# A change to a kernel

A Trainium2 kernel in raw Bass. Each change is traced through the code before it is run; then its result is given, and at the end why.

## The inputs

From the reference program:

~~~python
D_MODEL = 1024
BATCH = 1
SEQ = 256
DEPTH = 2
CHUNK = 64
EPS = 1e-6
N_A = DEPTH // 2
N_B = DEPTH - N_A
A_CHUNK = 128
A_DFF = 2 * D_MODEL
A_GROUPS = 8
A_GROUP_DIM = A_DFF // A_GROUPS
B_HEADS = 16
B_HEAD_DIM = D_MODEL // B_HEADS
N_LEFT_CHUNKS = 8
BAND = (N_LEFT_CHUNKS + 1) * CHUNK
MAX_REL = 256
ATTN_SCALE = B_HEAD_DIM ** -0.5
NEG_INF = -1e30
FFN_HIDDEN = -(-8 * D_MODEL // (3 * 256)) * 256
CONV_CH = D_MODEL // 4
CONV_WIDTH = 31
MOBA_HEADS = 4
MOBA_HEAD_DIM = D_MODEL // 16
MOBA_WIDTH = MOBA_HEADS * MOBA_HEAD_DIM
MOBA_BLOCK = 256
MOBA_TOPK = 3
MOBA_Q_CHUNK = 64
GLA_HEADS = 4
GLA_WIDTH = D_MODEL // 2
GLA_DV = GLA_WIDTH // GLA_HEADS
GLA_DK = GLA_DV // 2
GLA_GATE_RANK = 16
GLA_TAU = 16.0
GLA_CHUNK = 32
MIX_WIDTH = CONV_CH + MOBA_WIDTH + GLA_WIDTH
D_FF = 2816
FFN_CONV_WIDTH = 3
NORM_EPS = 1e-6
NEG_INF_2 = -1e30
COL_A = 2 * CONV_CH
COL_B = 3 * MOBA_WIDTH
COL_C_Q = GLA_HEADS * GLA_DK
COL_C_K = GLA_HEADS * GLA_DK
COL_C_V = GLA_WIDTH
def setup_inputs(seed=0):
    out = dict(first_inputs(seed))
    for name, value in second_inputs(seed + 1).items():
        if name != "x":
            out[name + "_2"] = value
    return out
def setup_inputs(seed=0):
    import zlib
    import numpy as np
    out = dict(_drawn_inputs(seed))
    spreads = {}
    factors = {'a_sgu_norm': 4.077,
     'kv_norm': 6.094,
     'b_norm': 8.0,
     'b_rel_bias': 3.802,
     'conv_b_2': 2.864,
     'conv_ln_b_2': 6.536,
     'ffn_conv_b_2': 3.083}
    for name, (base, spread) in spreads.items():
        noise = np.random.default_rng([zlib.crc32(name.encode()), seed]).standard_normal(out[name].shape)
        drawn = base * np.exp(spread * noise) if base else spread * noise
        out[name] = __import__('jax').numpy.asarray(drawn.astype(out[name].dtype))
    for name, factor in factors.items():
        out[name] = (out[name] * factor).astype(out[name].dtype)
    return out
~~~

## The kernel

This version passes the check below. Parts that the changes do not touch are left out, as marked.

~~~python
from contextlib import ExitStack
import numpy as np
import concourse.bass as bass
from concourse import mybir
P = 128
F32 = mybir.dt.float32
F32R = mybir.dt.float32r
U32 = mybir.dt.uint32
ALU = mybir.AluOpType
ACT = mybir.ActivationFunctionType
AX = mybir.AxisListType
D = 1024
SEQ = 256
M = SEQ // P
KT = D // P
# ... lines 16 to 20 left out
HEADS, DH = 16, 64
# ... lines 22 to 28 left out
RANK = 16
TAU = 16.0
EPS, LN_EPS = 1e-6, 1e-5
SLOTS = 4
UNIT = 2048
# ... lines 34 to 37 left out
U_KVQ = U_DOWN0 + CTF
U_WO = U_KVQ + 12
# ... lines 40 to 47 left out
C_IN, C_GLU0, C_KVQ = 0, 8, 8 + CTF
# ... lines 49 to 51 left out
def two_blocks_kernel(nc, x_in, stream, cols, bs_col, ws_t, gs_row, fin_row, fin2_row, rel_rows, ffn_cw,
                      conv_w, conv_ln, moba_g, gla_g, gate_w, gate_b, gate_in, out):
    ctx = ExitStack()
    with ctx:
        def sem(name):
            return ctx.enter_context(nc.semaphore(name))
        base = 16512
        def at(name, shape, offset, dt=F32):
            return nc.alloc_sbuf_tensor_at(name, [P] + shape, dt, offset=base + 4 * offset)
# ... lines 61 to 64 left out
        o_yh = o_xl + KT * SEQ
        o_yl = o_yh + 22 * SEQ
        o_sc = o_yl + 22 * SEQ
# ... lines 68 to 70 left out
        whi = at("whi", [SLOTS, UNIT], o_hi, F32R)
        wlo = at("wlo", [SLOTS, UNIT], o_lo, F32R)
        x = at("x", [M, D], o_x)
        xth = at("xth", [KT, SEQ], o_xh, F32R)
        xtl = at("xtl", [KT, SEQ], o_xl, F32R)
        yth = at("yth", [22 * SEQ], o_yh, F32R)
        ytl = at("ytl", [22 * SEQ], o_yl, F32R)
        yth3 = yth[:, :].rearrange("p (k t) -> p k t", t=SEQ)
        ytl3 = ytl[:, :].rearrange("p (k t) -> p k t", t=SEQ)
# ... lines 80 to 85 left out
        ident = const("ident", [P])
        cmask = const("cmask", [2 * P])
        tri = const("tri", [P])
        ones = const("ones", [P])
# ... lines 90 to 97 left out
        stat = const("stat", [320])
# ... lines 99 to 110 left out
        sg = at("sg", [2, M, 256], o_sc)
        yy = at("yy", [2, M, 256], o_sc + 1024)
        us = at("us", [2, M, 512], o_sc)
        cv = at("cv", [2, 4, SEQ], o_sc + 2048)
        pr = at("pr", [2, 2, SEQ], o_sc + 4096)
# ... lines 116 to 124 stand in the diff
        sgc = at("sgc", [M, 256], o_sc + 1088)
        hc = at("hc", [M, 256], o_sc + 1600)
        mqk = at("mqk", [M, 512], o_sc + 1088)
        pt2 = at("pt2", [2, 384], o_sc + 1088)
        gqk = at("gqk", [M, 512], o_sc + 2112)
        sb2 = at("sb2", [2, 384], o_sc + 2112)
# ... lines 131 to 142 left out
        mqT = at("mqT", [2, SEQ], o_sa + 1792)
        mkT = at("mkT", [2, SEQ], o_sa + 2304)
        mv = at("mv", [M, 256], o_sa + 2816)
# ... lines 146 to 154 left out
        mo = at("mo", [M, 256], o_sb + 2688)
        msq = at("msq", [M, 256], o_sc + 6720)
# ... lines 157 to 163 stand in the diff
        x_loaded = [sem(f"x_loaded{m}") for m in range(M)]
        gains_loaded, consts_loaded, consts_made, made = (
            sem(n) for n in ("gains_loaded", "consts_loaded", "consts_made", "made"))
        n_add, n_tr, n_gm, n_hi, n_lo, n_sq, n_ms, n_r = (
            sem("norm_" + n) for n in ("added", "transposed", "gained", "hi", "lo", "squared", "meaned", "rms"))
        q_gm, q_hi, q_lo = sem("qnorm_gained"), sem("qnorm_hi"), sem("qnorm_lo")
        f_row, f_app, f_out = sem("final_row"), sem("final_applied"), sem("out_stored")
        f_ms, f_rt = sem("final_meaned"), sem("final_rms")
        a_ev, a_vsq, a_vsum, a_ms, a_r, a_vn, a_sp, a_spc, a_y, a_tr, a_hi, a_lo = (
# ... lines 173 to 184 stand in the diff
        x_pad, x_sig, x_gated, x_ctr, x_cpad, x_tap = (
            sem("conv_" + n) for n in ("padded", "sigmoid", "gated", "transposed", "kept", "tap"))
        x_ltr, x_bn, x_ag, x_lms, x_lr, x_nrm, x_btr, x_sl = (
            sem("conv_ln_" + n) for n in ("transposed", "stats", "mean", "var", "rstd", "normed", "back", "silu"))
        x_ev = sem("mix_kept")
        x_gT, x_gTc, x_lg, x_z, x_ab, x_ex, x_ln, x_la, x_cs = (
            sem("gla_" + n) for n in ("gate_transposed", "gate_t_kept", "logit", "logit_scaled", "abs", "exp",
# ... lines 192 to 208 left out
        def rms(k, m):
            return stat[:, 2 * k + m:2 * k + m + 1]
        def ssq(k, m, n=1):
            return stat[:, 40 + 2 * k + m:40 + 2 * k + m + n]
        STATS = {0: 0, 1: 1, 2: 2, 3: 3, 4: 5, 5: 6, 6: 7, 7: 8}
        FIN1, FIN2 = 4, 9
        ROUNDS = 10
        def pair_bank(pair, m):
            return acc[(pair % 2) * 2 + m]
# ... lines 218 to 220 left out
        PAIR_KVQ = PAIR_DOWN0
        PAIR_WO = PAIR_KVQ
        PAIR_GLU1 = PAIR_WO
        PAIR_DOWN1 = (PAIR_GLU1 + CTF) % 2
        def pair_mix(l):
# ... lines 226 to 232 stand in the diff
            if m == 0:
                eng.wait_ge(m0_done, ct + 1 + 2 * t)
            else:
                eng.wait_ge(unit_used, u + 4 * t)
# ... lines 237 to 263 left out
        def _(pool):
# ... lines 265 to 302 left out
            pool.wait_ge(n_r, 1)
# ... lines 304 to 306 left out
            pool.tensor_scalar(stat[:, 66:68], stat[:, 64:66], 1.0 / DFF_A, EPS, ALU.mult, ALU.add).then_inc(a_ms, 1)
            pool.wait_ge(a_ms, 1)
# ... lines 309 to 320 stand in the diff
            root(3)
            pool.wait_ge(g_lo, 2 * CTF)
            pool.dma_start(frow[:, :], fin_row.to_broadcast([P, D])).then_inc(f_row, 16)
            final_root(FIN1, 0)
            def head_root(l, i, w):
                pool.wait_ge(x_oss, 2 * l + i + 1)
                pool.tensor_scalar(stat[:, 80 + 8 * i:88 + 8 * i], stat[:, 96 + 8 * i:104 + 8 * i], 1.0 / w, EPS,
                                   ALU.mult, ALU.add).then_inc(x_oms, 1)
# ... lines 329 to 331 left out
            for l in range(2):
# ... lines 333 to 342 left out
                for i in range(POOL_TAPS):
                    dst = ptap if i else cacc2
# ... lines 345 to 364 left out
        def _(act):
            act.dma_start(gcol[:, :, :], cols).then_inc(gains_loaded, 16)
            def hi(U, t=0):
                if U >= TOTAL:
                    return
                s = U % SLOTS
                act.wait_ge(raw_ready[s], 16 * (U // SLOTS + 1) + 16 * t)
                if U >= SLOTS:
                    act.wait_ge(unit_used, U - SLOTS + 1 + 4 * t)
                act.activation(whi[:, s, :], raw[:, s, :], ACT.Copy).then_inc(hi_ready, 1)
# ... lines 375 to 451 left out
            def glu(e, U0, C0, k, pair):
                def silu(j, t=0):
                    for m in range(M):
# ... lines 455 to 457 left out
                        act.activation(sg[:, j % 2, m, :], pair_bank(j + pair, m)[:, 0:256], ACT.Silu,
                                       scale=rms(STATS[k], m)).then_inc(g_silu, 1)
# ... lines 460 to 481 left out
            norm(2)
            hi(U_KVQ + 2)
            hi(U_KVQ + 3)
            for q in range(4):
                m, c = divmod(q, 2)
# ... lines 487 to 506 stand in the diff
                    act.wait_ge(t_pt, h + 1)
                    if i >= 2:
                        act.wait_ge(t_o, h - 1)
                    act.activation(pt[:, i % 2, :], banks[i % 2][:, 0:384], ACT.Copy).then_inc(t_ptc, 1)
                def exp(i):
                    h = h0 + i
                    for m in range(M):
                        act.wait_ge(t_mx, 2 * h + m + 1)
                        w = sb[:, i % 2, 0:P] if m == 0 else sb[:, i % 2, P:3 * P]
                        act.activation(w, w, ACT.Exp, bias=stat[:, s0 + 2 * i + m:s0 + 2 * i + m + 1],
# ... lines 517 to 567 stand in the diff
            glu(1, U_GLU1, C_GLU1, 3, PAIR_GLU1)
            for m in range(M):
                square(FIN1, m, n_add, 4 * 3 + 2 * m + 2)
            norm(4)
            for m in range(M):
                square(5, m, f_app, m + 1)
            for l in range(2):
# ... lines 575 to 583 left out
                for m in range(M):
                    wait_group(act, C0, U0 + 2, m)
                    act.activation(sgc[:, m, :], pair_bank(pair, m)[:, 256:512], ACT.Sigmoid,
                                   scale=rms(r, m)).then_inc(x_sig, 1)
# ... lines 588 to 602 left out
                def keep(j, dst, n=512, func=ACT.Copy, tiles=range(M)):
                    for m in tiles:
                        wait_group(act, C0 + j, U0 + MIX_END[j], m)
                        act.activation(dst[:, m, :], pair_bank(j + pair, m)[:, 0:n], func,
                                       scale=rms(r, m)).then_inc(x_ev, 1)
# ... lines 608 to 622 left out
                act.activation(kdt[:, :, :].rearrange("p m c -> p (m c)"), tb[0][:, :], ACT.Copy).then_inc(x_kdc, 1)
# ... lines 624 to 627 left out
                act.activation(mqT[:, :, :].rearrange("p a t -> p (a t)"), tb[1][:, :], ACT.Copy).then_inc(x_mcp, 1)
                act.wait_ge(x_mtr, 2 * l + 2)
# ... lines 630 to 636 stand in the diff
                    act.activation(og[:, :, :].rearrange("p m (a b d) -> p b (m a) d", b=2, d=DV)[:, b, :, :],
                                   tb[0][:, :].rearrange("p (c d) -> p c d", d=DV), ACT.Copy).then_inc(x_oc, 1)
                o_keep(0)
                h_keep(0)
                hi(U0 + 12)
                act.wait_ge(x_btr, l + 1)
                for a in range(2):
                    act.activation(ycs[:, a, :], tb[3][:, a * SEQ:(a + 1) * SEQ], ACT.Silu, scale=cln[:, l, a, 0:1],
                                   bias=cln[:, l, a, 1:2]).then_inc(x_sl, 1)
# ... lines 646 to 721 left out
        def _(dve):
            def lo(U, t=0):
                if U >= TOTAL:
                    return
                s = U % SLOTS
                dve.wait_ge(hi_ready, U + 1 + 4 * t)
                dve.tensor_tensor(wlo[:, s, :], raw[:, s, :], whi[:, s, :], ALU.subtract).then_inc(lo_ready, 1)
# ... lines 729 to 847 left out
            for q in range(4):
                if q == 0:
                    dve.wait_ge(n_lo, 12)
                gain(q, 7, xg).then_inc(q_gm, 1)
            lo(U_KVQ + 2)
            lo(U_KVQ + 3)
            for q in range(4):
                m, c = divmod(q, 2)
                s = slice(4 * c, 4 * c + 4), slice(m * P, (m + 1) * P)
# ... lines 857 to 867 stand in the diff
                    h = h0 + i
                    dve.wait_ge(t_p, 2 * h + 2)
                    rd = stat[:, s0 + 4 * n + 2 * i:s0 + 4 * n + 2 * i + 2]
                    dve.reciprocal(rd, stat[:, s0 + 2 * n + 2 * i:s0 + 2 * n + 2 * i + 2]).then_inc(t_rd, 1)
                    dve.wait_ge(t_rd, h + 1)
                    dve.wait_ge(t_o, h + 1)
                    dve.tensor_tensor(dst(i), o_banks[i % 2].rearrange("p (m d) -> p m d", d=DH),
                                      rd.unsqueeze(2).to_broadcast([P, M, DH]), ALU.mult).then_inc(t_on, 1)
                def begin(i):
                    h = h0 + i
                    dve.wait_ge(t_s, h + 1)
                    if i >= 2:
                        dve.wait_ge(t_pt, h - 1)
                    b = bias(i)
                    dve.scalar_tensor_tensor(sb[:, i % 2, 0:P], s_banks[i % 2][:, 0:P], scale, b[:, P:2 * P],
                                             ALU.mult, ALU.add)
                    dve.scalar_tensor_tensor(sb[:, i % 2, P:3 * P], s_banks[i % 2][:, P:3 * P], scale, b,
                                             ALU.mult, ALU.add).then_inc(t_sb, 1)
                    dve.wait_ge(t_sb, h + 1)
                    for m, w in enumerate((sb[:, i % 2, 0:P], sb[:, i % 2, P:3 * P])):
# ... lines 888 to 952 stand in the diff
            glu(1, U_GLU1, 3, PAIR_GLU1)
            def apply(r, e, m):
# ... lines 955 to 957 left out
                else:
                    dve.wait_ge(n_r, r + 1)
# ... lines 960 to 975 left out
            for l in range(2):
# ... lines 977 to 1071 left out
                dve.wait_ge(x_pa, (POOL_TAPS - 1) * (l + 1))
                dve.wait_ge(x_tap1, (TAPS - POOL_TAPS + 1) * l + TAPS - POOL_TAPS)
                dve.tensor_tensor(cacc[:, 1, :], cacc[:, 1, :], cacc2[:, :], ALU.add).then_inc(x_tap1, 1)
# ... lines 1075 to 1081 stand in the diff
                    dve.wait_ge(x_ltr, l + 1)
                    dve.bn_stats(bnst[:, m, 0:6], tb[3][:, m * 256:(m + 1) * 256]).then_inc(x_bn, 1)
                    dve.wait_ge(x_bn, 2 * l + m + 1)
                    dve.bn_aggr(mvv[:, m, :], bnst[:, m, 0:6]).then_inc(x_ag, 1)
                dve.wait_ge(x_lr, l + 1)
                for m in range(M):
                    dve.tensor_scalar(cvn[:, m, :], tb[3][:, m * 256:(m + 1) * 256], mvv[:, m, 0:1],
                                      stat[:, 74 + m:75 + m], ALU.subtract, ALU.mult).then_inc(x_nrm, 1)
# ... lines 1090 to 1116 left out
                for m in range(M):
                    s = slice(4, 8), slice(m * P, (m + 1) * P)
                    dve.wait_ge(x_yh, 4 * l + 2 + m)
                    dve.tensor_tensor(ytl3[:, s[0], s[1]], xg[:, 1 + m, :].rearrange("p (k t) -> p k t", t=P),
                                      yth3[:, s[0], s[1]], ALU.subtract).then_inc(x_yl, 1)
                begin(3)
                lo(U0 + 13)
# ... lines 1124 to 1130 stand in the diff
                dve.tensor_reduce(stat[:, 104:112], msq[:, :, :].rearrange("p m (h d) -> p (m h) d", d=DH), AX.X,
                                  ALU.add).then_inc(x_oss, 1)
                lo(U0 + 14)
                dve.wait_ge(x_or, 2 * l + 2)
                m3 = mo[:, :, :].rearrange("p m (h d) -> p (m h) d", d=DH)
                dve.tensor_tensor(m3, m3, stat[:, 120:128].unsqueeze(2).to_broadcast([P, 8, DH]),
                                  ALU.mult).then_inc(x_on, 1)
# ... lines 1138 to 1147 left out
                def taps10(j, t=0):
                    dve.wait_ge(f_t0, CTF * l + j + 1 + 2 * t)
                    for tap, s in ((1, f_t1), (0, f_t2)):
                        back = 2 - tap
                        for a in range(4):
                            src = tb[2 * (j % 2) + a // 2][:, (a % 2) * SEQ:(a % 2 + 1) * SEQ - back]
                            dst = cv[:, j % 2, a, back:SEQ]
# ... lines 1155 to 1198 left out
        def _(pe):
# ... lines 1200 to 1203 left out
            def in_group(o, m, U, t=0, a=xth, b=xtl, norm=None, count=0, mid=None, hooks={}):
                for half in range(2):
                    s = (U + half) % SLOTS
                    if m == 0:
                        pe.wait_ge(lo_ready, U + half + 1 + 4 * t)
                    if norm is not None:
                        pe.wait_ge(norm, count + 2 * m + half + 1)
                    for kk in range(4):
                        kt = 4 * half + kk
                        ts = slice(m * P, (m + 1) * P)
                        ws = slice(512 * kk, 512 * kk + 512)
                        mm = split3(o, a[:, kt, ts], b[:, kt, ts], whi[:, s, ws], wlo[:, s, ws], kt == 0, kt == KT - 1)
                        if kt == 1 and mid is not None:
                            mid()
                        if kt in hooks:
                            hooks[kt]()
                    if m == 1 and half == 0:
                        mm.then_inc(unit_used, 1)
                mm.then_inc(m0_done if m == 0 else unit_used, 1)
            def turn(o, i, n=P):
                return pe.transpose(o, i, ident[0:n, 0:n])
# ... lines 1225 to 1260 left out
            def last_turn(k):
                return lambda: norm_turn(k, 3, n_add, 4 * (k - 1) + 4)
# ... lines 1263 to 1306 left out
            def glu(e, U0, k, pair):
# ... lines 1308 to 1316 left out
                def step(j, t=0):
                    for m in range(M):
                        if j >= 2:
                            pe.wait_ge(g_mul, 2 * CTF * e + 2 * (j - 2) + m + 1 + 4 * t)
                        in_group(pair_bank(j + pair, m)[:, :], m, U0 + 2 * j, t, norm=n_lo if j == 0 else None,
                                 count=4 * k, mid=last_turn(k) if j == 0 and m == 0 else None)
# ... lines 1323 to 1330 left out
            def glu_ready(e):
# ... lines 1332 to 1334 left out
                    else:
                        pe.wait_ge(g_lo, CTF * e + j + 1)
# ... lines 1337 to 1361 stand in the diff
                    if i >= 2:
                        pe.wait_ge(t_on if shared else t_sb, h - 1)
                    p, c = slice(DH * (i % 2), DH * (i % 2) + DH), i // 2
                    pe.matmul(s_banks[i % 2][:, 0:P], q[p, c, 0:P], kk[p, c, 0:P], start=True, stop=True)
                    pe.matmul(s_banks[i % 2][:, P:3 * P], q[p, c, P:2 * P], kk[p, c, :], start=True,
                              stop=True).then_inc(t_s, 1)
                def p_turn(i):
                    h = h0 + i
                    pe.wait_ge(t_p, 2 * h + 2)
                    if i >= 2 or (i and p_banks[0] is p_banks[1]):
                        pe.wait_ge(t_ptc, h if p_banks[0] is p_banks[1] else h - 1)
                    for n3 in range(3):
                        mm = turn(p_banks[i % 2][:, n3 * P:(n3 + 1) * P], sb[:, i % 2, n3 * P:(n3 + 1) * P])
                    mm.then_inc(t_pt, 1)
                def pv(i):
                    h = h0 + i
                    pe.wait_ge(t_ptc, h + 1)
                    if i >= 2:
                        pe.wait_ge(t_on, h - 1)
                    o = o_banks[i % 2]
                    pe.matmul(o[:, 0:DH], pt[:, i % 2, 0:P], v(0, i), start=True, stop=True)
                    pe.matmul(o[:, DH:2 * DH], pt[:, i % 2, P:2 * P], v(0, i), start=True, stop=False)
# ... lines 1384 to 1443 stand in the diff
                norm_turn(4, q, f_app, 1)
            for l in range(2):
                U0, k = gu(l), 4 + 2 * l
                pair = pair_mix(l)
                def step(j, m0={}, m1={}, end=None):
                    for m in range(M):
# ... lines 1450 to 1454 left out
                        in_group(pair_bank(j + pair, m)[:, :], m, U0 + MIX_END[j] - 2, norm=n_lo if j == 0 else None,
                                 count=4 * k, mid=last_turn(k) if j == 0 and m == 0 and l else None,
                                 hooks=m1 if m else m0)
# ... lines 1458 to 1464 left out
                for kt in range(KT):
                    ws = slice(RANK * kt, RANK * kt + RANK)
# ... lines 1467 to 1567 left out
                def y_turn(m):
                    pe.wait_ge(x_on2, 2 * l + m + 1)
                    if m:
                        pe.wait_ge(x_yg, 3 * l + 1)
                    for i in range(4):
                        mm = turn(tb[0][:, i * P:(i + 1) * P], og[:, m, i * P:(i + 1) * P])
                    mm.then_inc(x_ytr, 1)
                def mo_turn():
                    pe.wait_ge(x_on, l + 1)
                    pe.wait_ge(x_yg, 3 * l + 2)
                    for a in range(2):
# ... lines 1579 to 1585 stand in the diff
                        for f, a in parts:
                            f(*a)
                    return run
                step(1, m0={1: conv_turn, 3: logits})
                step(2, m0={5: cumsum}, m1={1: qk_turn})
                step(3, m0={5: kd_turn}, end=all_of((gla_scores, (0,)), (gla_scores, (1,))),
                     m1={5: lambda: state_inc(0)})
# ... lines 1593 to 1595 left out
                for m in range(M):
                    pe.wait_ge(x_ev, 10 * l + 2 + m + 1)
                    for kt in range(KT):
                        ts, ws = slice(m * P, (m + 1) * P), slice(256 * kt, 256 * kt + 256)
# ... lines 1600 to 1662 left out
def _in_units(w, parts):
    units = []
    for cols in parts:
        block = np.concatenate([w[:, a:a + n] for a, n in cols], axis=1).reshape(KT, P, -1)
        if block.shape[2] == 512:
            for half in range(2):
                units.append(block[4 * half:4 * half + 4].transpose(1, 0, 2).reshape(P, UNIT))
        else:
            units.append(block.transpose(1, 0, 2).reshape(P, UNIT))
    return units
# ... lines 1673 to 1679 left out
def kernel(x, a_norm, a_w_in, a_sgu_norm, a_w_spatial, a_b_spatial, a_w_out, kv_norm, w_kv, b_norm, b_w_q,
# ... lines 1681 to 1684 left out
    from concourse.bass_utils import run_bass_kernel_spmd
    A = np.asarray
# ... lines 1687 to 1695 stand in the diff
    for l in range(2):
        w_out = _out_units(A(w_out_2)[l])
        units += _in_units(A(w_in_2)[l], mix) + [w_out[i] for i in MIX_ORDER]
        units += _in_units(A(ffn_w_up_2)[l], _gate_up(CTF)) + _out_units(A(ffn_w_down_2)[l])
    assert len(units) == TOTAL
# ... lines 1701 to 1709 left out
        "cols": _tiles(np.stack(gains)),
# ... lines 1711 to 1735 left out
~~~

## The check

Each version is built for the chip and then run in the instruction-level simulator with its race detector on. The run must end, and the outputs must be finite and agree with the reference within bounds. A version can fail by a data race, a semaphore race, a deadlock, NaN or inf, wrong values, a read of memory that it has not written, or a refusal by the build. The simulator fills memory that was never written with NaN and refuses most reads of bytes that still belong to an earlier tile.

## Change 1, to the kernel above

~~~diff
--- before.py
+++ after.py
@@ -116,9 +116,10 @@
         kT = at("kT", [KT, SEQ], o_sc)
         qT = at("qT", [KT, SEQ], o_sc + 2048)
         vt = at("vt", [M, D], o_sc + 4096)
-        st = at("st", [M, 512], o_yh + 16 * SEQ)
-        sb1 = at("sb1", [2, 384], o_sc + 6144)
-        pt1 = at("pt1", [2, 384], o_sc + 6912)
+        sb1 = at("sb1", [2, 2, 384], o_sc + 6144)
+        pt1 = at("pt1", [6 * P], o_yh + 16 * SEQ)
+        krow = at("krow", [SEQ], o_yh + 16 * SEQ + 6 * P)
+        kdiag = at("kdiag", [M, P], o_yl + 16 * SEQ)
         rb = at("rb", [2, 2, SEQ], o_sc + 7680)
         hpad = at("hpad", [2, TAPS - 1 + SEQ], o_sc)
         cacc = at("cacc", [2, SEQ], o_sc + 576)
@@ -157,7 +158,9 @@
         ptap = at("ptap", [SEQ], o_sc + 8768)
         cacc2 = at("cacc2", [SEQ], o_sb + 3200)
         acc = [ctx.enter_context(nc.psum_tensor(f"acc{i}", [P, 512], F32)) for i in range(4)]
-        tb = [ctx.enter_context(nc.psum_tensor(f"tb{i}", [P, 512], F32)) for i in range(4)]
+        tb01 = ctx.enter_context(nc.psum_tensor("tb01", [P, 2, 512], F32))
+        tb = [tb01[:, 0, :], tb01[:, 1, :]]
+        tb += [ctx.enter_context(nc.psum_tensor(f"tb{i}", [P, 512], F32)) for i in (2, 3)]
         raw_ready = [sem(f"raw_ready{i}") for i in range(SLOTS)]
         hi_ready, lo_ready, unit_used = sem("hi_ready"), sem("lo_ready"), sem("unit_used")
         m0_done, out_group = sem("m0_done"), sem("out_group")
@@ -173,12 +176,16 @@
             sem("gmlp_" + n) for n in ("act", "v_squared", "v_summed", "v_meaned", "v_rms", "v_normed", "spatial",
                                        "spatial_kept", "gated", "transposed", "hi", "lo"))
         g_silu, g_mul, g_tr, g_hi, g_lo = (sem("glu_" + n) for n in ("silu", "gated", "transposed", "hi", "lo"))
-        k_ev, k_tr, k_cp = (sem("kvq_" + n) for n in ("kept", "transposed", "copied"))
+        v_ev, q_ev, k_cp, k_dg, k_row, k_rc = (
+            sem("kvq_" + n) for n in ("v_kept", "q_kept", "k_scaled", "rms_diagonal", "rms_row", "rms_row_kept"))
+        s_s, s_sb, s_mx, s_p, s_rd, s_nm, s_pt, s_ptc, s_o = (
+            sem("pair_" + n) for n in ("scores", "biased", "max", "exp", "denominator", "p_normed", "p_transposed",
+                                       "p_kept", "pv"))
         rb_ld, rb_ok = sem("relbias_loaded"), sem("relbias_masked")
         t_s, t_sb, t_mx, t_p, t_rd, t_pt, t_ptc, t_o, t_on = (
             sem("attn_" + n) for n in ("scores", "biased", "max", "exp", "denominator", "p_transposed", "p_kept",
                                        "pv", "normed"))
-        w_tr, w_hi, w_lo = (sem("attn_out_" + n) for n in ("transposed", "hi", "lo"))
+        w_hi, w_lo = (sem("attn_out_" + n) for n in ("hi", "lo"))
         f_ev, f_tr, f_t0, f_t1, f_t2, f_si, f_pr, f_hi, f_lo = (
             sem("ffn_" + n) for n in ("kept", "transposed", "tap2", "tap1", "tap0", "silu", "product", "hi", "lo"))
         x_ld, x_gh, x_gl = sem("gate_loaded"), sem("gate_hi"), sem("gate_lo")
@@ -226,7 +233,6 @@
             return (PAIR_DOWN1 + l) % 2
         def pair_fdown(l):
             return (pair_mix(l) + CTF) % 2
-        KQ_BANK = [(tb[0], tb[1]), (tb[2], tb[3]), (tb[3], tb[3]), (tb[0], tb[1])]
         def out_bank(pair, m, c):
             return acc[((m + pair) % 2) * 2 + c]
         def wait_group(eng, ct, u, m, t=0):
@@ -309,12 +315,17 @@
             pool.tensor_tensor(stat[:, 68:70], stat[:, 66:68], mhalf[:, 0:2], ALU.pow).then_inc(a_r, 1)
             root(1)
             root(2)
+            pool.wait_ge(n_r, STATS[2] + 1)
+            for m in range(M):
+                pool.tensor_scalar(kdiag[:, m, :], ident[:, :], rms(STATS[2], m), None, ALU.mult).then_inc(k_dg, 1)
+            pool.tensor_scalar(stat[:, 20:22], stat[:, 2 * STATS[2]:2 * STATS[2] + 2], float(DH) ** -0.5, None,
+                               ALU.mult).then_inc(k_dg, 1)
             for c in range(HEADS // 2):
                 if c == 0:
                     pool.wait_ge(q_lo, 4)
                     pool.wait_ge(n_sq, 2 * 2 + 2)
                 if c >= 2:
-                    pool.wait_ge(t_sb, 2 * (c - 2) + 2)
+                    pool.wait_ge(s_sb, c - 1)
                 pool.dma_start(rb[:, c % 2, :, :], rel_rows[:, 2 * c:2 * c + 2, :]).then_inc(rb_ld, 16)
                 pool.wait_ge(rb_ld, 16 * (c + 1))
                 pool.memset(rb[0:CHUNK, c % 2, :, P + CHUNK:2 * P], NEG).then_inc(rb_ok, 1)
@@ -487,20 +498,35 @@
                 act.wait_ge(q_gm, q + 1)
                 act.activation(yth3[:, 4 * c:4 * c + 4, m * P:(m + 1) * P],
                                xg[:, q, :].rearrange("p (k t) -> p k t", t=P), ACT.Copy).then_inc(q_hi, 1)
-            def kvq_keep(j):
-                for m in range(M):
-                    wait_group(act, C_KVQ + j, U_KVQ + 2 * j + 2, m)
-                    if j == 0 and m == 0:
-                        act.wait_ge(n_r, STATS[2] + 1)
-                        act.wait_ge(q_lo, 4)
-                    if j % 3 == 1:
-                        o = vt[:, m, 512 * (j // 3):512 * (j // 3) + 512]
-                    else:
-                        i = (0, 0, 1, 2, 0, 3)[j]
-                        if i:
-                            act.wait_ge(k_tr, 2 * (i - 1) + m + 1)
-                        o = st[:, m, :]
-                    act.activation(o, pair_bank(j + PAIR_KVQ, m)[:, :], ACT.Copy, scale=rms(STATS[2], m)).then_inc(k_ev, 1)
+            def v_keep(c):
+                m, j = c % 2, 5 * (c // 2)
+                wait_group(act, C_KVQ + j, U_KVQ + 2 * j + 2, m)
+                act.activation(vt[:, m, 512 * (c // 2):512 * (c // 2) + 512], pair_bank(j + PAIR_KVQ, m)[:, :], ACT.Copy,
+                               scale=rms(STATS[2], m)).then_inc(v_ev, 1)
+            def q_keep(c):
+                b, j = c % 2, 2 + 2 * (c // 2)
+                wait_group(act, C_KVQ + j, U_KVQ + 2 * j + 2, b)
+                act.activation(qT[:, 2 * c:2 * c + 2, :].rearrange("p f t -> p (f t)"), pair_bank(j + PAIR_KVQ, b)[:, :],
+                               ACT.Copy).then_inc(q_ev, 1)
+            def row_keep():
+                act.wait_ge(k_row, 1)
+                act.activation(krow[:, :], tb[3][:, 0:SEQ], ACT.Copy).then_inc(k_rc, 1)
+            def pair_exp(p):
+                for m in range(M):
+                    act.wait_ge(s_mx, 2 * p + m + 1)
+                    for h in range(2):
+                        w = sb1[:, p % 2, h, 0:P] if m == 0 else sb1[:, p % 2, h, P:3 * P]
+                        i = 4 * p + 2 * m + h
+                        act.activation(w, w, ACT.Exp, bias=stat[:, 136 + i:137 + i],
+                                       accum_out=stat[:, 168 + i:169 + i]).then_inc(s_p, 1)
+            def pair_keep(p):
+                act.wait_ge(s_pt, 2 * p + 1)
+                act.activation(pt1[:, 0:512], tb[2][:, :], ACT.Copy).then_inc(s_ptc, 1)
+                act.wait_ge(s_pt, 2 * p + 2)
+                act.activation(pt1[:, 512:768], tb[3][:, 0:SEQ], ACT.Copy).then_inc(s_ptc, 1)
+            def y_hi(p):
+                act.wait_ge(s_o, p + 1)
+                act.activation(yth3[:, 8 + p, :], tb[3][:, SEQ:2 * SEQ], ACT.Copy).then_inc(w_hi, 1)
             def heads(h0, n, sb, pt, s0, banks):
                 def keep(i):
                     h = h0 + i
@@ -517,51 +543,52 @@
                                        accum_out=stat[:, s0 + 2 * n + 2 * i + m:s0 + 2 * n + 2 * i + m + 1]
                                        ).then_inc(t_p, 1)
                 return exp, keep
-            def y_hi(b):
-                act.wait_ge(w_tr, b + 1)
-                m, c = b % 2, b // 2
-                act.activation(yth3[:, 8 + 4 * c:12 + 4 * c, m * P:(m + 1) * P],
-                               tb[2 + m][:, :].rearrange("p (k t) -> p k t", t=P), ACT.Copy).then_inc(w_hi, 1)
-            h_exp, h_keep = heads(0, HEADS, sb1, pt1, 136, [tb[2], tb[2]])
-            for j in range(1, 4):
-                kvq_keep(j - 1)
-                hi(U_KVQ + 2 * j + 2)
-                hi(U_KVQ + 2 * j + 3)
-            h_exp(0)
-            h_keep(0)
-            h_exp(1)
-            kvq_keep(3)
+            act.wait_ge(n_r, STATS[2] + 1)
+            v_keep(0)
+            hi(U_KVQ + 4)
+            v_keep(1)
+            hi(U_KVQ + 5)
+            row_keep()
+            hi(U_KVQ + 6)
+            hi(U_KVQ + 7)
+            hi(U_KVQ + 8)
+            q_keep(0)
+            q_keep(1)
+            hi(U_KVQ + 9)
+            pair_exp(0)
             hi(U_KVQ + 10)
-            h_keep(1)
-            h_exp(2)
-            h_keep(2)
-            h_exp(3)
+            pair_keep(0)
+            pair_exp(1)
+            y_hi(0)
             hi(U_KVQ + 11)
-            h_keep(3)
-            h_exp(4)
-            h_keep(4)
-            h_exp(5)
-            kvq_keep(4)
-            h_keep(5)
-            h_exp(6)
+            pair_keep(1)
+            pair_exp(2)
+            y_hi(1)
             hi(U_KVQ + 12)
-            h_keep(6)
-            h_exp(7)
+            pair_keep(2)
+            pair_exp(3)
+            q_keep(2)
+            y_hi(2)
+            q_keep(3)
             hi(U_KVQ + 13)
-            h_keep(7)
-            kvq_keep(5)
-            y_hi(0)
-            y_hi(1)
-            for i in range(8, HEADS):
-                if i > 8:
-                    h_keep(i - 1)
-                h_exp(i)
-                if i == 8:
-                    hi(U_WO + 2)
-            h_keep(HEADS - 1)
-            y_hi(2)
+            pair_keep(3)
+            pair_exp(4)
             y_hi(3)
+            v_keep(2)
+            pair_keep(4)
+            pair_exp(5)
+            y_hi(4)
+            v_keep(3)
+            hi(U_WO + 2)
+            pair_keep(5)
+            pair_exp(6)
+            y_hi(5)
+            pair_keep(6)
+            pair_exp(7)
             hi(U_WO + 3)
+            y_hi(6)
+            pair_keep(7)
+            y_hi(7)
             hi(U_WO + 4)
             hi(U_WO + 5)
             norm(3)
@@ -630,7 +657,7 @@
                 act.activation(mkT[:, :, :].rearrange("p a t -> p (a t)"), tb[2][:, :], ACT.Copy).then_inc(x_mcp, 1)
                 keep(4, mv, 256)
                 hi(U0 + 11)
-                h_exp, h_keep = heads(HEADS + 4 * l, 4, sb2, pt2, 232 + 24 * l, [tb[1], tb[1]])
+                h_exp, h_keep = heads(4 * l, 4, sb2, pt2, 232 + 24 * l, [tb[1], tb[1]])
                 h_exp(0)
                 def o_keep(b):
                     act.wait_ge(x_o, 2 * l + b + 1)
@@ -857,11 +884,39 @@
                 dve.wait_ge(q_hi, q + 1)
                 dve.tensor_tensor(ytl3[:, s[0], s[1]], xg[:, q, :].rearrange("p (k t) -> p k t", t=P),
                                   yth3[:, s[0], s[1]], ALU.subtract).then_inc(q_lo, 1)
-            def kq_copy(i, m):
-                dst, c = (qT, kT)[i % 2 == 0], i // 2
-                dve.wait_ge(k_tr, 2 * i + m + 1)
-                dve.tensor_copy(dst[:, 4 * c:4 * c + 4, m * P:(m + 1) * P],
-                                KQ_BANK[i][m][:, :].rearrange("p (k t) -> p k t", t=P)).then_inc(k_cp, 1)
+            def k_scale(c):
+                b, j = c % 2, 1 + 2 * (c // 2)
+                wait_group(dve, C_KVQ + j, U_KVQ + 2 * j + 2, b)
+                dve.tensor_tensor(kT[:, 2 * c:2 * c + 2, :], pair_bank(j + PAIR_KVQ, b)[:, :].rearrange("p (f t) -> p f t", t=SEQ),
+                                  krow[:, :].unsqueeze(1).to_broadcast([P, 2, SEQ]), ALU.mult).then_inc(k_cp, 1)
+            def pair_begin(p):
+                dve.wait_ge(s_s, p + 1)
+                dve.wait_ge(rb_ok, p + 1)
+                if p >= 2:
+                    dve.wait_ge(s_pt, 2 * (p - 1))
+                w, b = sb1[:, p % 2, :, :], rb[:, p % 2, :, :]
+                dve.scalar_tensor_tensor(w[:, :, 0:P], tb01[:, :, 0:P], stat[:, 20:21], b[:, :, P:2 * P], ALU.mult,
+                                         ALU.add)
+                dve.scalar_tensor_tensor(w[:, :, P:3 * P], tb01[:, :, P:3 * P], stat[:, 21:22], b, ALU.mult,
+                                         ALU.add).then_inc(s_sb, 1)
+                dve.wait_ge(s_sb, p + 1)
+                for m, cols in enumerate((slice(0, P), slice(P, 3 * P))):
+                    i = 136 + 4 * p + 2 * m
+                    dve.tensor_reduce(stat[:, i:i + 2], w[:, :, cols], AX.X, ALU.max, negate=True).then_inc(s_mx, 1)
+            def pair_norm(p):
+                dve.wait_ge(s_p, 4 * p + 4)
+                rd = stat[:, 200 + 4 * p:204 + 4 * p]
+                dve.reciprocal(rd, stat[:, 168 + 4 * p:172 + 4 * p]).then_inc(s_rd, 1)
+                dve.wait_ge(s_rd, p + 1)
+                for m, cols in enumerate((slice(0, P), slice(P, 3 * P))):
+                    w = sb1[:, p % 2, :, cols]
+                    o = dve.tensor_tensor(w, w, rd[:, 2 * m:2 * m + 2].unsqueeze(2).to_broadcast([P, 2, P * (m + 1)]),
+                                          ALU.mult)
+                o.then_inc(s_nm, 1)
+            def y_lo(p):
+                dve.wait_ge(w_hi, p + 1)
+                dve.tensor_tensor(ytl3[:, 8 + p, :], tb[3][:, SEQ:2 * SEQ], yth3[:, 8 + p, :],
+                                  ALU.subtract).then_inc(w_lo, 1)
             def heads(h0, n, sb, s0, bias, dst, s_banks, o_banks):
                 scale = float(DH) ** -0.5
                 def finish(i):
@@ -888,65 +943,48 @@
                         dve.tensor_reduce(stat[:, s0 + 2 * i + m:s0 + 2 * i + m + 1], w, AX.X, ALU.max,
                                           negate=True).then_inc(t_mx, 1)
                 return begin, finish
-            def rel(i):
-                dve.wait_ge(rb_ok, i // 2 + 1)
-                return rb[:, (i // 2) % 2, i % 2, :]
-            qTo = qT[:, :, :].rearrange("p c (m d) -> p c m d", d=P)
-            def y_lo(b):
-                m, c = b % 2, b // 2
-                s = slice(8 + 4 * c, 12 + 4 * c), slice(m * P, (m + 1) * P)
-                dve.wait_ge(w_hi, b + 1)
-                dve.tensor_tensor(ytl3[:, s[0], s[1]], tb[2 + m][:, :].rearrange("p (k t) -> p k t", t=P),
-                                  yth3[:, s[0], s[1]], ALU.subtract).then_inc(w_lo, 1)
-            begin, finish = heads(0, HEADS, sb1, 136, rel,
-                                  lambda i: qTo[:, i // 2, :, DH * (i % 2):DH * (i % 2) + DH],
-                                  tb[0:2], [tb[0][:, 384:512], tb[1][:, 384:512]])
             lo(U_KVQ + 4)
             lo(U_KVQ + 5)
-            kq_copy(0, 0)
-            kq_copy(0, 1)
             lo(U_KVQ + 6)
+            dve.wait_ge(k_rc, 1)
+            k_scale(0)
+            k_scale(1)
             lo(U_KVQ + 7)
             lo(U_KVQ + 8)
-            kq_copy(1, 0)
-            kq_copy(1, 1)
-            begin(0)
+            dve.wait_ge(k_dg, 3)
+            pair_begin(0)
             lo(U_KVQ + 9)
-            begin(1)
-            finish(0)
+            pair_norm(0)
+            pair_begin(1)
             lo(U_KVQ + 10)
-            begin(2)
-            finish(1)
-            kq_copy(2, 0)
-            begin(3)
-            finish(2)
-            kq_copy(2, 1)
+            pair_norm(1)
+            y_lo(0)
+            k_scale(2)
+            k_scale(3)
+            pair_begin(2)
             lo(U_KVQ + 11)
-            begin(4)
-            finish(3)
-            begin(5)
-            finish(4)
-            begin(6)
-            finish(5)
+            y_lo(1)
+            pair_norm(2)
+            pair_begin(3)
             lo(U_KVQ + 12)
-            begin(7)
-            finish(6)
+            y_lo(2)
+            pair_norm(3)
+            pair_begin(4)
             lo(U_KVQ + 13)
-            finish(7)
-            kq_copy(3, 0)
-            kq_copy(3, 1)
-            y_lo(0)
-            y_lo(1)
-            for i in range(8, HEADS):
-                begin(i)
-                if i > 8:
-                    finish(i - 1)
-                if i == 9:
-                    lo(U_WO + 2)
-            finish(HEADS - 1)
-            y_lo(2)
             y_lo(3)
+            pair_norm(4)
+            pair_begin(5)
+            y_lo(4)
+            pair_norm(5)
+            lo(U_WO + 2)
+            pair_begin(6)
+            y_lo(5)
+            pair_norm(6)
+            pair_begin(7)
             lo(U_WO + 3)
+            y_lo(6)
+            pair_norm(7)
+            y_lo(7)
             lo(U_WO + 4)
             lo(U_WO + 5)
             norm(3)
@@ -1075,7 +1113,7 @@
                 state(6)
                 lo(U0 + 11)
                 moc = mo[:, :, :].rearrange("p m (h d) -> p m h d", d=DH)
-                begin, finish = heads(HEADS + 4 * l, 4, sb2, 232 + 24 * l, lambda i: cmask[:, :],
+                begin, finish = heads(4 * l, 4, sb2, 232 + 24 * l, lambda i: cmask[:, :],
                                       lambda i: moc[:, :, i, :], tb[2:4], [tb[2][:, 384:512], tb[3][:, 384:512]])
                 begin(0)
                 for m in range(M):
@@ -1124,7 +1162,7 @@
                 finish(2)
                 finish(3)
                 mof = mo[:, :, :].rearrange("p m c -> p (m c)")
-                dve.wait_ge(t_on, HEADS + 4 * l + 4)
+                dve.wait_ge(t_on, 4 * l + 4)
                 dve.wait_ge(x_yg, 3 * l + 2)
                 dve.tensor_tensor(msq[:, :, :].rearrange("p m c -> p (m c)"), mof, mof, ALU.mult).then_inc(x_osq, 1)
                 dve.wait_ge(x_osq, 2 * l + 2)
@@ -1337,25 +1375,70 @@
                 return ready
             turn0 = glu(0, U_GLU0, 1, PAIR_GLU0)
             out_product(2, U_DOWN0, CTF, PAIR_DOWN0, 0, glu_ready(0), lambda j: turn0(CTF - 1) if j == 0 else None)
-            def kvq_turn(i, m):
-                pe.wait_ge(k_ev, 2 * (0, 2, 3, 5)[i] + m + 1)
-                if i == 0:
-                    pe.wait_ge(q_gm, 4)
-                elif i == 2:
-                    pe.wait_ge(k_cp, 2 * i + m)
-                elif i == 3:
-                    pe.wait_ge(t_on, 7 + m)
-                for n in range(4):
-                    mm = turn(KQ_BANK[i][m][:, n * P:(n + 1) * P], st[:, m, n * P:(n + 1) * P])
-                mm.then_inc(k_tr, 1)
-            def kvq_step(j, m0={}, m1={}):
-                for m in range(M):
-                    if j >= 2:
-                        pe.wait_ge(k_ev, 2 * (j - 2) + m + 1)
-                    a, b = (yth3, ytl3) if j % 3 == 2 else (xth, xtl)
-                    in_group(pair_bank(j + PAIR_KVQ, m)[:, :], m, U_KVQ + 2 * j, a=a, b=b,
-                             norm=n_lo if j == 0 else q_lo if j == 2 else None, count=8 if j == 0 else 0,
-                             mid=last_turn(2) if j == 0 and m == 0 else None, hooks=m1 if m else m0)
+            def kq_step(j, a, b, kept, n, hooks={}):
+                for half in range(2):
+                    s = (U_KVQ + 2 * j + half) % SLOTS
+                    pe.wait_ge(lo_ready, U_KVQ + 2 * j + half + 1)
+                    for f in range(4):
+                        if half == 0 and f % 2 == 0 and kept is not None:
+                            pe.wait_ge(kept, n + f // 2 + 1)
+                        o = pair_bank(j + PAIR_KVQ, f // 2)[:, SEQ * (f % 2):SEQ * (f % 2) + SEQ]
+                        for kk in range(4):
+                            kt, ws = 4 * half + kk, slice(512 * kk + P * f, 512 * kk + P * f + P)
+                            pe.matmul(o, whi[:, s, ws], a[:, kt, :], start=kt == 0 and f % 2 == 0, stop=False,
+                                      skip_group_check=True)
+                            pe.matmul(o, whi[:, s, ws], b[:, kt, :], start=False, stop=False, skip_group_check=True)
+                            mm = pe.matmul(o, wlo[:, s, ws], a[:, kt, :], start=False, stop=kt == KT - 1,
+                                           skip_group_check=True)
+                        if f == 3:
+                            mm.then_inc(unit_used, 1)
+                        elif half and f == 1:
+                            mm.then_inc(m0_done, 1)
+                        if (half, f) in hooks:
+                            hooks[half, f]()
+            def v_step(c, m0={}, m1={}):
+                j = 5 * c
+                for m in range(M):
+                    if c:
+                        pe.wait_ge(k_cp, 2 + m + 1)
+                    in_group(pair_bank(j + PAIR_KVQ, m)[:, :], m, U_KVQ + 2 * j, norm=None if c else n_lo, count=8,
+                             mid=last_turn(2) if c == 0 and m == 0 else None, hooks=m1 if m else m0)
+            def rms_row():
+                pe.wait_ge(q_gm, 4)
+                pe.wait_ge(k_dg, 2)
+                for m in range(M):
+                    mm = pe.matmul(tb[3][:, m * P:(m + 1) * P], ones[:, :], kdiag[:, m, :], start=True, stop=True)
+                mm.then_inc(k_row, 1)
+            def scores(p):
+                pe.wait_ge(q_ev, p // 2 + 1)
+                pe.wait_ge(k_cp, p // 2 + 1)
+                if p >= 1:
+                    pe.wait_ge(s_sb, p)
+                for m in range(M):
+                    for h in range(2):
+                        r = slice(DH * h, DH * h + DH)
+                        mm = pe.matmul(tb[h][:, P * m:P * (2 * m + 1)], qT[r, p, P * m:P * m + P],
+                                       kT[r, p, 0:P * (m + 1)], start=True, stop=True)
+                mm.then_inc(s_s, 1)
+            def p_turn(p):
+                pe.wait_ge(s_nm, p + 1)
+                if p >= 1:
+                    pe.wait_ge(w_lo, p)
+                for i in range(6):
+                    o = tb[2][:, P * i:P * i + P] if i < 4 else tb[3][:, P * (i - 4):P * (i - 3)]
+                    mm = turn(o, sb1[:, p % 2, i // 3, P * (i % 3):P * (i % 3) + P])
+                    if i in (3, 5):
+                        mm.then_inc(s_pt, 1)
+            def pv(p):
+                pe.wait_ge(s_ptc, 2 * p + 2)
+                pe.wait_ge(v_ev, 2 * (p // 4) + 2)
+                for kk in range(M):
+                    for h in range(2):
+                        mm = pe.matmul(tb[3][DH * h:DH * h + DH, SEQ + P * kk:2 * SEQ],
+                                       vt[:, kk, P * p + DH * h:P * p + DH * h + DH],
+                                       pt1[:, 3 * P * h + 2 * P * kk:3 * P * h + 2 * P + P * kk], start=kk == 0,
+                                       stop=kk == 1, skip_group_check=True)
+                mm.then_inc(s_o, 1)
             def heads(h0, n, q, kk, sb, pt, v, s_banks, p_banks, o_banks, shared=False):
                 def scores(i):
                     h = h0 + i
@@ -1384,60 +1467,25 @@
                     pe.matmul(o[:, DH:2 * DH], pt[:, i % 2, 2 * P:3 * P], v(1, i), start=False,
                               stop=True).then_inc(t_o, 1)
                 return scores, p_turn, pv
-            h_s, h_t, h_v = heads(0, HEADS, qT, kT, sb1, pt1, lambda m, i: vt[:, m, DH * i:DH * i + DH],
-                                  tb[0:2], [tb[2], tb[2]], [tb[0][:, 384:512], tb[1][:, 384:512]], shared=True)
-            def beside(p):
-                def run():
-                    i = p // 2
-                    if p == 0:
-                        pe.wait_ge(k_cp, 4)
-                    if p % 2 == 0:
-                        if i < 8:
-                            h_s(i)
-                        if 1 <= i <= 8:
-                            h_t(i - 1)
-                    elif 1 <= i <= 8:
-                        h_v(i - 1)
-                    if p in (5, 7):
-                        kvq_turn(2, (p - 5) // 2)
-                return run
-            kvq_step(0)
-            kvq_step(1, m0={7: lambda: (kvq_turn(0, 0), kvq_turn(0, 1))})
-            kvq_step(2)
-            kvq_step(3, m0={7: lambda: (kvq_turn(1, 0), kvq_turn(1, 1))}, m1={3: beside(0), 5: beside(1), 7: beside(2)})
-            for j in (4, 5):
-                kvq_step(j, *({kt: beside(8 * j - 29 + 4 * m + kt // 2) for kt in (1, 3, 5, 7)} for m in range(M)))
-            qTo = qT[:, :, :].rearrange("p c (m d) -> p c m d", d=P)
-            def y_turn(b):
-                m, c = b % 2, b // 2
-                pe.wait_ge(t_on, 8 * c + 8)
-                for i in range(4):
-                    mm = turn(tb[2 + m][:, i * P:(i + 1) * P], qTo[:, 4 * c + i, m, :])
-                mm.then_inc(w_tr, 1)
-            y_turn(0)
-            y_turn(1)
-            kvq_turn(3, 0)
-            kvq_turn(3, 1)
-            pe.wait_ge(k_cp, 8)
-            h_s(8)
+            v_step(0)
+            kq_step(1, xth, xtl, None, 0, hooks={(0, 0): rms_row})
+            pe.wait_ge(q_lo, 4)
+            kq_step(2, yth3, ytl3, v_ev, 0)
+            kq_step(3, xth, xtl, k_cp, 0, hooks={
+                (0, 1): lambda: scores(0), (1, 1): lambda: (scores(1), p_turn(0)), (1, 3): lambda: pv(0)})
+            kq_step(4, yth3, ytl3, q_ev, 0, hooks={
+                (0, 1): lambda: (scores(2), p_turn(1)), (0, 3): lambda: pv(1), (1, 1): lambda: (scores(3), p_turn(2)),
+                (1, 3): lambda: pv(2)})
+            v_step(1, m0={1: lambda: p_turn(3), 3: lambda: scores(4), 5: lambda: pv(3)},
+                   m1={3: lambda: (scores(5), p_turn(4)), 7: lambda: pv(4)})
             def wo_ready(j):
                 if isinstance(j, tuple):
-                    pe.wait_ge(k_ev, 12)
-                elif j % 2 == 0:
-                    pe.wait_ge(w_lo, 2 * (j // 2) + 2)
-            def beside_out(i):
-                def run():
-                    if i > 8:
-                        h_v(i - 1)
-                    h_t(i)
-                    if i + 1 < HEADS:
-                        h_s(i + 1)
-                    if i == HEADS - 1:
-                        h_v(i)
-                        y_turn(2)
-                        y_turn(3)
-                return run
-            out_product(3, U_WO, 4, PAIR_WO, 8, wo_ready, hooks={(i // 4, i % 4): beside_out(8 + i) for i in range(8)})
+                    pe.wait_ge(*((v_ev, 4) if j[1] else (q_ev, 4)))
+                else:
+                    pe.wait_ge(w_lo, 2 * j + 2)
+            out_product(3, U_WO, 4, PAIR_WO, 8, wo_ready, hooks={
+                (0, 1): lambda: (scores(6), p_turn(5)), (0, 3): lambda: pv(5), (1, 1): lambda: (scores(7), p_turn(6)),
+                (1, 3): lambda: pv(6), (2, 0): lambda: p_turn(7), (2, 2): lambda: pv(7)})
             turn1 = glu(1, U_GLU1, 3, PAIR_GLU1)
             out_product(4, U_DOWN1, CTF, PAIR_DOWN1, 0, glu_ready(1), lambda j: turn1(CTF - 1) if j == 0 else None)
             for q in range(2):
@@ -1579,7 +1627,7 @@
                         for m in range(M):
                             mm = turn(tb[0][:, a * SEQ + m * P:a * SEQ + (m + 1) * P], mo[:, m, a * P:(a + 1) * P])
                     mm.then_inc(x_ytr, 1)
-                h_s, h_t, h_v = heads(HEADS + 4 * l, 4, mqT, mkT, sb2, pt2, lambda m, i: mv[:, m, DH * i:DH * i + DH],
+                h_s, h_t, h_v = heads(4 * l, 4, mqT, mkT, sb2, pt2, lambda m, i: mv[:, m, DH * i:DH * i + DH],
                                       tb[2:4], [tb[1], tb[1]], [tb[2][:, 384:512], tb[3][:, 384:512]], shared=True)
                 def all_of(*parts):
                     def run():
@@ -1687,9 +1735,9 @@
     units = _in_units(A(a_w_in)[0], [[(512 * j, 512)] for j in (4, 5, 6, 7, 0, 1, 2, 3)])
     units += _out_units(A(a_w_out)[0])
     units += _in_units(A(ffn_w_gate_up)[0], _gate_up(CTF)) + _out_units(A(ffn_w_down)[0])
-    for j in range(2):
-        units += _in_units(A(w_kv), [[(512 * j, 512)], [(D + 512 * j, 512)]])
-        units += _in_units(A(b_w_q)[0], [[(512 * j, 512)]])
+    k, v, q = ([_in_units(w, [[(c + 512 * j, 512)]]) for j in range(2)]
+               for w, c in ((A(w_kv), 0), (A(w_kv), D), (A(b_w_q)[0], 0)))
+    units += v[0] + k[0] + q[0] + k[1] + q[1] + v[1]
     units += _out_units(A(b_w_o)[0])
     units += _in_units(A(ffn_w_gate_up)[1], _gate_up(CTF)) + _out_units(A(ffn_w_down)[1])
     mix = [[(0, 512)], [(1280, 512)], [(1792, 512)], [(512, 512)], [(1024, 256)], [(2320, 512)]]
~~~

### Trace

1. Hunks in order.
- SBUF: `st` goes. `sb1` becomes [2,2,384] at o_sc+6144, `pt1` [768] at o_yh+16·SEQ, `krow` [256] after it, `kdiag` [2,128] at o_yl+16·SEQ.
- PSUM: `tb01` [P,2,512] replaces two tensors; `tb[0]`, `tb[1]` become views.
- Semaphores: `k_ev`, `k_tr`, `w_tr` go; `v_ev`, `q_ev`, `k_dg`, `k_row`, `k_rc` and the `s_*` set arrive. `KQ_BANK` goes.
- Pool: `kdiag` and `stat[:,20:22]` writes; the rb gate becomes `s_sb`.
- Act, DVE: pair routines and new orders; mixer heads restart at `4 * l`.
- PE: `kq_step`, `v_step`, `rms_row`, pair `scores`/`p_turn`/`pv`, `wo_ready`.
- Host: unit order v0,k0,q0,k1,q1,v1.

2. Space. `sb1` has 2·2·384 = 1536 words, 6144..7680, and `rb` starts at 7680: it fits exactly. `pt1` plus `krow` take 1024 words = 4·SEQ, so yth tiles 16..19; `kdiag` takes ytl tile 16. `yth3[:, 8+p]` stops at tile 15 and query tiles are 0..7. GLU products may have used tiles 16..21, so reuse needs ordering. `kdiag` is written by Pool after `n_r` reaches STATS[2]+1 = 3. Does the down product still read ytl tile 16 then? The rms for norm 2 needs the residual additions made from that product's complete output, as `square(..., n_add, ...)` shows for FIN1; the reads are past. `pt1`/`krow` are written by Act after the same `n_r` wait.

3. Unit order. Steps j=0..5 are v0,k0,q0,k1,q1,v1. `v_keep` uses j=5·(c//2): 0 and 5. `q_keep` uses 2+2·(c//2): 2, 4. `k_scale` uses 1+2·(c//2): 1, 3. All match the host. Column order inside a unit is 512·kk + column, so `whi[:, s, 512*kk+P*f : +P]` is feature tile f, and the product lands transposed as feature by token.

4. Count of group signals. `wait_group` waits `m0_done >= ct+1` for b=0 and `unit_used >= u` for b=1. `kq_step` raises `unit_used` at f==3 of each half (two in all) and `m0_done` at half 1, f 1. In half 1 bank 0 holds f=0,1, finished at f==1; bank 1 finishes at f==3. Totals per step, two and one, equal `in_group`'s.

5. PSUM flags in `kq_step`. Bank 0: f=0, kt=0 starts and clears the bank's bits; f=1 is on disjoint columns with start False, so it overwrites where bits are clear. The Trainium skill's PSUM page gives exactly that idiom. Half 1 never restarts. The first touch of each bank waits `kept`: step 2, pair banks of step 0, waits `v_ev` 1 and 2; step 3 waits `k_cp` 1, 2 (step 1's readers); step 4 waits `q_ev` 1, 2; `v_step(1)`, j=5, waits `k_cp` 3, 4 for step 3. Step 1 takes kept=None: its pair's previous user is the preceding out product. Is that read complete? Step 0 consumes normalized data of both token tiles, produced from both banks' additions, so yes. For WO, pair parity of 6: tuple j[1] selects `v_ev` 4 or `q_ev` 4; `out_bank(pair,m,c)` is `acc[((m+pair)%2)*2+c]`. The tuple's convention lies in left-out code; the old wait was k_ev 12 for both. With j[1] = m and PAIR_WO equal to PAIR_KVQ, m=0 uses the pair of steps 0,2,4 (last read by `q_keep` 2,3) and m=1 the pair of 1,3,5 (`v_keep` 2,3). Consistent if j[1] is m.

6. RMS row. `kdiag` is ident·rms; ones-transposed times diagonal gives rms of token t on every partition, into `tb[3][:,0:256]`. `k_dg` 2 covers both diagonals. The scale write gives rms/8 per query token in `stat[:,20:21]` and 21; the query side gets gain only and its scale comes at biasing. `stat` columns 20,21 against `rms(k,m)` = 2k+m: ROUNDS = 10 puts k at most 9, column 19. Free. `rms_row` writes tb[3] after `q_gm` 4, the reader of norm transposes; n=2 start matmuls in distinct columns, each with complete group, keep data since only bits clear. `k_dg` increments of Pool are ordered on Pool; `k_dg` 3 is awaited by DVE before `pair_begin(0)`.

7. `scores(p)`. Tile `2*c` of `qT` for c=0: b=0, f=0,1. `q_ev >= p//2+1` gives p=0,1 → 1; p=7 → 4. `tb[h]` at `P*m : P*(2m+1)`: m=0 → 0:128; m=1 → 128:384. Keys 0:128 and 0:256. h selects row tiles 0..63 and 64..127, so the two heads run in different row tiles. They write different banks, tb[0] and tb[1], thereby avoiding the row-tile collision that page warns of. Order m outer, h inner: m=1,h=0 goes to tb[0] while m=0,h=1 is in tb[1]; same row tile as its own bank. Reuse waits `s_sb >= p`. Only the second bias op increments, but DVE is a strict FIFO queue per the skill, and the earlier op has the same start quadrant; completion order of the first is close in the same way as the old `begin`, whose two ops share one increment.

8. DVE reads `tb01[:, :, 0:P]` across two banks in one PSUM input; the advanced page allows several banks per instruction. The other input `b` is SBUF: one PSUM tensor input. `stat[:,20:21]` is an fp32 scalar. Rank: [P,2,128] on all. `tb01` at two whole banks of 2 KiB, total 4 + 2 + 2 = 8 banks. Legal.

9. sb1 reuse: `pair_begin(p)` for p>=2 waits `s_pt >= 2(p-1)`, so transposes of pair p-2 (totals 2(p-2)+2) are done. Exp: four increments, `s_p` 4p+4. Columns: bias 136+4p+2m+h → 136..167, sums 168..199, reciprocals 200..231; mixer starts at 232. The reduce writes two columns h=0,1 with negate, matching. `pair_norm` normalises both slices; `s_nm` on the second op. `p_turn` then reads the first slice too, relying on DVE in-order completion as before.

10. `p_turn`: i//3 head, i%3 block; h0 blocks at tb[2] 0..383, h1's first at 384, the others in tb[3] 0:256. Waits `w_lo >= p`: y of pair p-1 read from tb[3] upper half. That also implies `w_hi`, `s_o`, then `s_ptc` 2p: pt1 and tb[2] free. At p=0, tb[3] was read by `row_keep`; scores(0) needed `k_cp` 1, which needed `k_rc`. Closed. tb[3] hazards: Act reads `tb[3][:,0:SEQ]` only after `s_pt` 2p+2; `pv` writes after `s_ptc` 2p+2. Ordered. tb[2]'s read by Act starts at `s_pt` 2p+1 while PE writes tb[3]: different banks.

11. `pv`: output tb[3] partitions 64h.., stationary v [128 tokens, 64]; moving pt1 3P·h+2P·kk, width 2P then P. Layout per head: block 0 = (query tile 0, key 0), block 1 = (q1,k0), block 2 = (q1,k1). kk=0 moves blocks 0,1 → queries 0..255; kk=1 moves block 2, output SEQ+P..2SEQ. Correct. Bits: kk=0 starts per head in separate quadrants; kk=1 accumulates. K is 128 so a single row tile. dtype: pt1, vt are F32 both; consistent.

12. Deadlock. Does any engine wait in an order that crosses? PE in step 3: (0,1) scores(0) needs `q_keep(0)` and `k_scale(0)`. Step 3 start waits `k_cp` 1,2; done. (1,1): scores(1), `p_turn(0)` needs `pair_norm(0)`, which DVE runs after `lo(U_KVQ+9)`. That needs `hi(U_KVQ+9)`, which Act places after `q_keep(1)`; `hi(9)` waits `unit_used` for unit 5, step 2's second half: done. `raw_ready` 9 likewise. PE half 1 of step 3 needs lo of unit 7: earlier. pair_exp(0) precedes. Good. `pv(0)` at (1,3) after unit 7's increment, needs `pair_keep(0)`, which Act does after `hi(10)`; `hi(10)` waits `unit_used` 7, unit 6 = step 3 half 0: done. Step 4: half 0 needs lo(8): done early. DVE `pair_begin(1)`, `lo(10)`, `pair_norm(1)`, `y_lo(0)`. (0,1): scores(2) needs `k_cp` 2 (p//2+1=2), `q_ev` 2, `s_sb` 2: fine; `p_turn(1)` needs w_lo 1. (0,3) `pv(1)`: Act `y_hi(0)`, `hi(11)` needs unit 7 used; done before. (1,1): scores(3), p_turn(2) needs pair_norm(2), after `k_scale(2)`, `k_scale(3)` (step 3 finished), `pair_begin(2)`, `lo(11)`, `y_lo(1)`. `pair_exp(2)` on Act precedes `y_hi(1)`; DVE's begin(2) precedes y_lo(1). Fine. (1,3) pv(2): Act `hi(12)` needs unit 8, step 4 half 0: done. 

13. `v_step(1)`: units 10, 11; lo(10), lo(11) done. m0 kt=1: `p_turn(3)` needs `pair_norm(3)`, after `lo(12)`, `y_lo(2)`; Act: `pair_exp(3)`, `q_keep(2)`, `y_hi(2)`, `q_keep(3)`, where step 4 is complete. kt=3: scores(4) needs `k_cp` 3, `q_ev` 3. kt=5: `pv(3)` needs `pair_keep(3)` after `hi(13)`, which needs `unit_used` for unit 9: done. m1, kt=3: scores(5), `p_turn(4)`; DVE `lo(13)`, `y_lo(3)`, `pair_norm(4)`. The unit 10 increment comes with the m1 half; nothing here awaits it first. kt=7: `pv(4)` needs `v_ev >= 2(4//4)+2 = 4`. Act must reach `v_keep(3)`, which waits `wait_group(..., 1)` for `unit_used >= U_KVQ+12`.

14. Does that increment precede the hook? In `in_group` the hook at kt=7 runs inside the loop, before the final `mm.then_inc(... unit_used, 1)`. That statement attaches to `mm`, the last `split3` matmul, already issued before the hook; attaching is by object, so the increment belongs to the matmul ahead of `pv(4)`. The wait on PE comes after that matmul in the queue, so unit 11's increment fires. Act before `v_keep(3)`: `pair_keep(4)` needs p_turn(4), done; `pair_exp(5)` needs begin(5) from scores(5), done; `y_hi(4)` waits `s_o >= 5`, that is `pv(4)`.

15. So Act's printed order is `v_keep(2)`, `pair_keep(4)`, `pair_exp(5)`, `y_hi(4)`, `v_keep(3)`. `y_hi(4)` needs `pv(4)`; `pv(4)` needs `v_ev` 4, raised only by `v_keep(3)`, which is behind `y_hi(4)` on the same in-order queue. Is the count right? `v_ev` increments once per `v_keep`: 0 → 1, 1 → 2, 2 → 3, 3 → 4. At p=4 the wait is 2·1+2 = 4, and only three can have come. The cycle is closed on every schedule.

16. Remaining: `wo_ready(j)` waits `w_lo >= 2j+2`, for two tiles of y per unit; mixer `t_on` restarts at 0, as no stage-B user of `t_*` is left. Neither changes the finding. Forecast: PE stands at `pv(4)` on `v_ev`, Act at `y_hi(4)` on `s_o`; a deadlock on every schedule.

Verdict before the run: it deadlocks (chance of passing: 3 in 100).

### Result

The version deadlocked.

~~~text
DeadlockException: Deadlock detected!
simulate(): machine quiescent with 30 timeline(s) still parked — deadlock:
  core 0 I-2516: parked on SemWait { wait: SyncWait { sync_type: semaphore, id: 174, ant_name: Some("attn_out_hi"), wait_mode: sem_ge_imm, wait_value: Some(5), wait_reg: None }, receive_overhead_ns: 7 }
  core 0 I-277: parked on SemWait { wait: SyncWait { sync_type: semaphore, id: 120, ant_name: Some("norm_squared"), wait_mode: sem_ge_imm, wait_value: Some(8), wait_reg: None }, receive_overhead_ns: 35 }
  core 0 I-5848: parked on SemWait { wait: SyncWait { sync_type: semaphore, id: 148, ant_name: Some("kvq_v_kept"), wait_mode: sem_ge_imm, wait_value: Some(4), wait_reg: None }, receive_overhead_ns: 29 }
[cut]
~~~

## Trying a fix

Steps 14 and 15 found it: the "kvq_v_kept" wait for 4 is `pv(4)` on PE, while Act stands at `y_hi(4)` ahead of `v_keep(3)`. The "attn_out_hi" wait for 5 is `y_lo(4)` on DVE. The message is cut. A repair must put `v_keep(3)` between `pair_keep(4)` and `y_hi(4)`.

~~~diff
--- before.py
+++ after.py
@@ -578,6 +578,6 @@
             pair_keep(4)
             pair_exp(5)
+            v_keep(3)
             y_hi(4)
-            v_keep(3)
             hi(U_WO + 2)
             pair_keep(5)
~~~

`v_keep(3)` now needs only `unit_used` at `U_KVQ+12`, raised by the matmul ahead of `pv(4)`; `v_ev` then reaches 4, `pv(4)` runs and `y_hi(4)` follows. No count or space changes. In the output product, `pv(5)` precedes the wait for `w_lo` 6 and `pv(7)` the wait for 8. The remaining risk is a race or wrong value that the deadlock hid, for instance in the unprinted convention of `j[1]`. Chance of passing: 82 in 100.

The patched version passed the check.

The run confirms that `v_keep(3)` ahead of `y_hi(4)` cures the deadlock; it was not run on a chip. All of the change stays, but `y_hi(4)` now queues behind `v_keep(3)`. The statement above that a repair must put it "between `pair_keep(4)` and `y_hi(4)`" is too narrow: `v_keep(3)` directly after `v_keep(2)` would also break the cycle, since the last `unit_used` increment that it waits for needs no `pair_keep(4)`. That place was not run.

## Why change 1 failed

The rule comes from the code: a wait on PE may not need an increment that Act raises only behind a wait for something that PE does only after its own wait.

Before the change, Act ran `kvq_keep(4)`, the last keep of the values, ahead of `h_keep(5)` and so of every `h_keep` from head 8 on. The second half of `vt` was therefore written before PE, which waits for `h_keep(8)` in `h_v(8)`, could use it.

A chip would hang too: these are semaphore waits on in-order queues, and the hang page of the Trainium skill lists unsatisfiable semaphore waits as a cause.

The trace in hindsight. Steps 13 to 15 decided it and hold. The first message shows the waits on PE and DVE; it does not show Act's wait on `s_o`, which step 16 named, because the output is cut. That the patched version passes with only that order changed bears the cycle out.

Step 5 rested partly on left-out lines: the meaning of `j[1]`, and what frees the banks used by step 1. Step 6 took from unprinted lines that `q_gm` 4 frees `tb[3]`. The patched version keeps those lines, and under this check they pass. Step 14's reading that the unit's last increment stays on the matmul ahead of the hook fits the run: with `pv(4)` still in that hook, `v_keep(3)` now gets its count.

To carry over. When a change reorders hand-written per-engine schedules, take each wait whose count jumps with the loop index (here `2 * (p // 4) + 2`, from 2 to 4 at p = 4) and check that every increment it needs precedes, on the producing engine, any wait for something that the consumer does only after that wait. A wait for the consumer's earlier work, such as that of `v_keep(3)` for `unit_used`, is harmless if that earlier work needs nothing that the producing engine does only after this wait.
